# A change to a kernel

A Trainium2 kernel in Tile for eight cores. Each change is traced through the code before it is run; then its result is given, and at the end why.

## The inputs

From the reference program:

~~~python
D_MODEL = 1024
BATCH = 1
SEQ = 256
DEPTH = 1
DEC_BATCH = 1
DEC_SEQ = 256
PAST_LEN = 128
N_MOD = 6
D_SGU = D_MODEL
CHUNK = 128
SGU_HEADS = D_SGU // 128
SGU_HEAD_DIM = D_SGU // SGU_HEADS
D_POOL = D_MODEL
POOL_WINDOWS = (2, 4, 8, 16)
POOL_GROUPS = len(POOL_WINDOWS)
POOL_GROUP_DIM = D_POOL // POOL_GROUPS
N_BRANCH = 2
D_IN = 2 * D_SGU + D_POOL + N_BRANCH * D_MODEL
N_GROUPS = 4
EXPERTS_PER_GROUP = 8
N_EXPERTS = N_GROUPS * EXPERTS_PER_GROUP
TOP_K = 2
D_EXPERT = D_MODEL // 2
EXPERT_BLOCK = 128
ALPHA = (2.0 * DEPTH) ** 0.25
BETA = (8.0 * DEPTH) ** -0.25
LN_EPS = 1e-5
kernel_name = "hybrid_sgu_pool_hmoe_encoder"
_drawn_inputs = setup_float32
def setup_float32(seed: int = 0) -> dict:
    key = jax.random.key(0)
    ks = jax.random.split(key, 32)
    def nrm(k, shape, scale):
        return jax.random.normal(k, shape, jnp.float32) * scale
    L, D = DEPTH, D_MODEL
    return {
        "x_prompt": nrm(ks[0], (BATCH, SEQ, D), 1.0),
        "x_sample": nrm(ks[1], (DEC_BATCH, DEC_SEQ, D), 1.0),
        "c_prompt": nrm(ks[2], (BATCH, D), 1.0),
        "c_sample": nrm(ks[3], (DEC_BATCH, D), 1.0),
        "w_mod": nrm(ks[4], (L, D, N_MOD * D), 0.5 * D ** -0.5),
        "b_mod": nrm(ks[5], (L, N_MOD * D), 0.01),
        "w_in": nrm(ks[6], (L, D, D_IN), D ** -0.5),
        "b_in": nrm(ks[7], (L, D_IN), 0.01),
        "w_spatial": nrm(ks[8], (L, SGU_HEADS, CHUNK, CHUNK), CHUNK ** -0.5),
        "b_spatial": 1.0 + nrm(ks[9], (L, SGU_HEADS, CHUNK), 0.1),
        "sgu_g": 1.0 + nrm(ks[10], (L, D_SGU), 0.05),
        "sgu_b": nrm(ks[11], (L, D_SGU), 0.01),
        "w_pool": nrm(ks[12], (L, POOL_GROUPS, POOL_GROUP_DIM, POOL_GROUP_DIM), POOL_GROUP_DIM ** -0.5),
        "pool_scale": 1.0 + nrm(ks[13], (L, D_POOL), 0.05),
        "w_branch_a": nrm(ks[14], (L, D_SGU, D), D_SGU ** -0.5),
        "w_branch_b": nrm(ks[15], (L, D_POOL, D), D_POOL ** -0.5),
        "w_out": nrm(ks[16], (L, D, D), BETA * D ** -0.5),
        "ln1_g": 1.0 + nrm(ks[17], (L, D), 0.05),
        "ln1_b": nrm(ks[18], (L, D), 0.01),
        "w_router_group": nrm(ks[19], (L, D, N_GROUPS), D ** -0.5),
        "b_router_group": nrm(ks[20], (L, N_GROUPS), 0.01),
        "w_router_expert": nrm(ks[21], (L, D, N_EXPERTS), D ** -0.5),
        "b_router_expert": nrm(ks[22], (L, N_EXPERTS), 0.01),
        "w_exp_gate": nrm(ks[23], (L, N_EXPERTS, D, D_EXPERT), D ** -0.5),
        "w_exp_up": nrm(ks[24], (L, N_EXPERTS, D, D_EXPERT), D ** -0.5),
        "w_exp_down": nrm(ks[25], (L, N_EXPERTS, D_EXPERT, D), BETA * D_EXPERT ** -0.5),
        "ln2_g": 1.0 + nrm(ks[26], (L, D), 0.05),
        "ln2_b": nrm(ks[27], (L, D), 0.01),
    }
def setup_float32(seed=0):
    import zlib
    import numpy as np
    out = dict(_drawn_inputs(seed))
    spreads = {}
    factors = {'b_mod': 8.0,
     'b_in': 8.0,
     'b_spatial': 8.0,
     'sgu_g': 22.994,
     'sgu_b': 64.0,
     'pool_scale': 8.0,
     'ln1_b': 5.219,
     'b_router_group': 57.491,
     'b_router_expert': 51.264,
     'ln2_b': 6.241}
    for name, (base, spread) in spreads.items():
        noise = np.random.default_rng([zlib.crc32(name.encode()), seed]).standard_normal(out[name].shape)
        drawn = base * np.exp(spread * noise) if base else spread * noise
        out[name] = __import__('jax').numpy.asarray(drawn.astype(out[name].dtype))
    for name, factor in factors.items():
        out[name] = (out[name] * factor).astype(out[name].dtype)
    return out
def setup_inputs():
    return {k: jnp.asarray(v).astype(jnp.bfloat16) for k, v in setup_float32(0).items()}
~~~

## The kernel

This version passes the check below. Parts that the changes do not touch are left out, as marked.

~~~python
import numpy as np
import ml_dtypes
import concourse.bass as bass
from concourse import mybir
BF = mybir.dt.bfloat16
F32 = mybir.dt.float32
U32 = mybir.dt.uint32
I32 = mybir.dt.int32
ALU = mybir.AluOpType
ACT = mybir.ActivationFunctionType
AX = mybir.AxisListType
GROUPS = [list(range(8))]
ALL = ("core_a", "core_b", "hbm")
ALPHA = 2.0 ** 0.25
EPS = 1e-5
CAP = 128
SLOTS = 4 * CAP
NMIN = 32
LIM = CAP
def input_shard_spec():
    return {
        "x_prompt": (None, ALL, None),
# ... lines 23 to 32 left out
    }
def _consts():
    p = np.arange(128)
    ident = np.eye(128, dtype=np.float32)
    pair = 0.5 * (p[:, None] % 64 == p[None, :] % 64)
    tri = p[:, None] < p[None, :]
    onesh = np.ones((128, 128), np.float32)
    c1 = np.concatenate([ident, pair, tri, onesh], axis=1).astype(ml_dtypes.bfloat16)
    mt = np.zeros((4, 256, 256), np.float32)
    for gi, w in enumerate((2, 4, 8, 16)):
        for t in range(256):
            lo = max(t - w // 2, 0)
# ... lines 45 to 49 left out
def kernel(tc, ins, outs):
    nc = tc.nc
    PE, DVE, AC, POOL, SP = nc.tensor, nc.vector, nc.scalar, nc.gpsimd, nc.sync
# ... lines 53 to 55 left out
    mt_d = nc.inline_tensor(mt_np, "const_mt")
    import contextlib
    es = contextlib.ExitStack()
    with es:
        es.enter_context(tc.manual_schedule(engines={
            mybir.EngineType.PE, mybir.EngineType.DVE, mybir.EngineType.Activation, mybir.EngineType.Pool, mybir.EngineType.SP}))
        sb = es.enter_context(tc.tile_pool(name="sb", bufs=1))
        psp = es.enter_context(tc.tile_pool(name="ps", bufs=1, space=bass.MemoryType.PSUM))
        SHARE = dict(
            o2="P1", ow="R", x2="R2", y2="R2x", st2="R3",
            xs2="R2x", hT="R3", mT="P2",
            xrec="A", frec="A", dall="C", xg="C", fs="C", aall="D", oh="D", y="D",
            wmod="WM", h2all="WM", win="W2", orec="W2", wout="WO", wlast="WO",
            wpl="P1", h2T="P1", wpT="P2", stm="P2", tA="R", r1="R", r2="R", tB="R2", h2f="R2",
            wbb="R3", iota_s="R3", wba="R4", x1="R4", wpb="R5", wrow="R5", xn="S1", h2b="S1",
            dT="S3", mg="S3", zp="S4", aT="S4", xs="S2", o="S2",
        )
        def T(shape, dt=F32, name=None):
            return sb.tile(list(shape), dt, name=name, tag=SHARE.get(name, name))
        def PS(name, dt=F32, shape=None, tag="ps", bufs=8):
            return psp.tile(shape or ([128, 512] if dt == F32 else [128, 1024]), dt, name=name, tag=tag, bufs=bufs)
        F16 = mybir.dt.float16
        cT = T([128, 2], BF, "cT")
        xt = T([128, 512], BF, "xt")
        c1 = T([128, 512], BF, "c1")
        wmod = T([128, 6144], BF, "wmod")
        ones1 = T([1, 128], BF, "ones1")
        DVE.memset(ones1[:], 1.0)
        actw = T([1, 128], F32, "actw")
        zeros1 = T([1, 128], BF, "zeros1")
        DVE.memset(zeros1[:], 0.0)
        SP.dma_start(out=cT[:, 0:1], in_=ins["c_prompt"].rearrange("o p -> p o"))
        SP.dma_start(out=cT[:, 1:2], in_=ins["c_sample"].rearrange("o p -> p o"))
        for h in range(2):
            for s, nm in enumerate(("x_prompt", "x_sample")):
                (AC if h == 0 else POOL).dma_start(out=xt[h * 64 + s * 32 : h * 64 + s * 32 + 32, :], in_=ins[nm][0, :, h * 512 : (h + 1) * 512])
        AC.dma_start(out=c1[:], in_=c1_d[:, :])
        AC.activation(actw[:], ones1[:], ACT.Gelu_apprx_tanh)
        for i in range(2):
            SP.dma_start(out=wmod[:, 1024 * i : 1024 * i + 1024], in_=ins["w_mod"][0, :, 1024 * i : 1024 * i + 1024])
        win = T([128, 5, 8, 128], BF, "win")
        winv = ins["w_in"][0].rearrange("(k p) (m c) -> m p k c", p=128, m=5)
        def load_win(m, n=4):
            w = 8 // n
            return [SP.dma_start(out=win[:, m, w * i : w * i + w], in_=winv[m][:, w * i : w * i + w, bass.ds(pid * 128, 128)]) for i in range(n)]
        rows = T([64, 128], BF, "rows")
        SP.dma_start(out=rows[0:48, :], in_=ins["b_mod"][0].rearrange("(a b) -> a b", b=128))
        SP.dma_start(out=rows[48:53, :], in_=ins["b_in"][0].rearrange("(m c) -> m c", m=5)[:, bass.ds(pid * 128, 128)])
        SP.dma_start(out=rows[53:61, :], in_=ins["pool_scale"][0].rearrange("(a b) -> a b", b=128))
        rv = T([1, 384], BF, "rv")
        SP.dma_start(out=rv[:, 256:384], in_=ins["b_spatial"][0])
        SP.dma_start(out=rv[:, 0:128], in_=ins["b_in"][0:1, bass.ds(1024 + pid * 128, 128)])
        SP.dma_start(out=rv[:, 128:256], in_=ins["b_in"][0:1, bass.ds(2048 + pid * 128, 128)])
        wsp = T([128, 128], BF, "wsp")
        sgb = T([128, 2, 128], BF, "sgb")
        mt = T([128, 2, 256], BF, "mt")
        wpl = T([128, 4, 2, 256], BF, "wpl")
        wbb = T([128, 8, 128], BF, "wbb")
        wba = T([128, 8, 128], BF, "wba")
        wout = T([128, 8, 1024], BF, "wout")
        lnp = T([128, 4, 512], BF, "lnp")
        wrg = T([128, 2, 16], BF, "wrg")
        wre = T([128, 2, 128], BF, "wre")
        rbr = T([1, 36], BF, "rbr")
        wg, wu, wd = [], [], []
        for e in range(4):
            wg.append(T([128, 2, 4, 512], BF, f"wg{e}")[:])
            if e < 3:
                wu.append(T([128, 2, 4, 512], BF, f"wu{e}")[:])
                wd.append(T([128, 4, 1024], BF, f"wd{e}")[:])
        held = {}
        def later_loads_1():
            r = load_win(0) + load_win(3) + load_win(4)
            SP.dma_start(out=mt[:], in_=mt_d[bass.ds(pid // 2, 1)].rearrange("g p a t -> p (g a) t"))
            SP.dma_start(out=wsp[:], in_=ins["w_spatial"][0, 0])
            SP.dma_start(out=sgb[:, 0], in_=ins["sgu_g"][0:1, :].broadcast_to([128, 128]))
            SP.dma_start(out=sgb[:, 1], in_=ins["sgu_b"][0:1, :].broadcast_to([128, 128]))
            for i in range(8):
                SP.dma_start(out=wmod[:, 2048 + 512 * i : 2560 + 512 * i], in_=ins["w_mod"][0, :, 2048 + 512 * i : 2560 + 512 * i])
            for g in range(4):
                SP.dma_start(out=wpl[:, g], in_=ins["w_pool"][0, g].rearrange("(a p) c -> p a c", p=128))
            for w_, nm in ((wbb, "w_branch_b"), (wba, "w_branch_a")):
                for i in range(4):
                    SP.dma_start(out=w_[:, 2 * i : 2 * i + 2], in_=ins[nm][0].rearrange("(k p) c -> p k c", p=128)[:, 2 * i : 2 * i + 2])
            SP.dma_start(out=wrg[:], in_=ins["w_router_group"][0].rearrange("(h p j) c -> p h (j c)", p=128, j=4))
            SP.dma_start(out=wre[:], in_=ins["w_router_expert"][0].rearrange("(h p j) c -> p h (j c)", p=128, j=4))
            SP.dma_start(out=rbr[:, 0:4], in_=ins["b_router_group"][0:1, :])
            SP.dma_start(out=rbr[:, 4:36], in_=ins["b_router_expert"][0:1, :])
            for k in range(8):
                for c in range(2):
                    SP.dma_start(out=wout[:, k, c * 512 : c * 512 + 512], in_=ins["w_out"][0, k * 128 : (k + 1) * 128, c * 512 : c * 512 + 512])
            for i, nm in enumerate(("ln1_g", "ln1_b", "ln2_g", "ln2_b")):
                for h in range(2):
                    SP.dma_start(out=lnp[h * 64 : (h + 1) * 64, i], in_=ins[nm][0:1, h * 512 : (h + 1) * 512].broadcast_to([64, 512]))
            for e in range(4):
                held[e] = load_gu(wg[e], "w_exp_gate", e)
                if e < 3:
                    load_gu(wu[e], "w_exp_up", e)
                    load_dn(wd[e], e)
            return r
        def load_gu(t_, nm, e):
            v = ins[nm][0][bass.ds(pid + 8 * e, 1)].rearrange("e (h p j) f -> p (e h) (j f)", p=128, j=4)
            tv = t_.rearrange("p h j f -> p h (j f)")
            w = 512 if e == 0 else 1024
            return [SP.dma_start(out=tv[:, h, a : a + w], in_=v[:, h, a : a + w]) for h in range(2) for a in range(0, 2048, w)]
        def load_dn(t_, e):
            v = ins["w_exp_down"][0][bass.ds(pid + 8 * e, 1)].rearrange("e (p c) f -> p (e c f)", c=4)
            tv = t_.rearrange("p c f -> p (c f)")
            w = 512 if e == 0 else 1024
            for a in range(0, 4096, w):
                SP.dma_start(out=tv[:, a : a + w], in_=v[:, a : a + w])
        xrec = T([128, 2, 8, 8, 32], BF, "xrec")
        mod1_rec = T([128, 8, 32], F32, "mod1_rec")
        mod2_rec = T([128, 8, 64], F32, "mod2_rec")
        vrec = T([128, 8, 8], F32, "vrec")
        dall = T([128, 8, 512], BF, "dall")
        aall = T([128, 8, 512], BF, "aall")
        mrec = T([128, 8, 64], BF, "mrec")
        recs = [xrec, mod1_rec, mod2_rec, vrec, dall, aall, mrec]
        es1 = contextlib.ExitStack()
        cc = es1.enter_context(
            tc.collective(replica_groups=GROUPS, shared_outs=[t[:] for t in recs], sems=len(recs) + 1, stream="c1"))
        X_X, X_M1, X_M2, X_V, X_D, X_A, X_MG, X_X2 = range(8)
        def allgather(cc, i, dst, src):
            inc = cc.remote_dma_broadcast_einops(dst, src, remote_sem=cc.sems[i], repeat="R p f -> S p R f")
            cc.wait_inc(cc.sems[i], inc, acquire=[dst])
        def alltoall(cc, i, dst, src):
            inc = cc.remote_dma_broadcast_einops(dst, src, remote_sem=cc.sems[i], rearrange="R p S f -> S p R f")
            cc.wait_inc(cc.sems[i], inc, acquire=[dst])
        ident = c1[:, 0:128]
        tri = c1[:, 256:384]
# ... lines 187 to 195 left out
        sg = [T([128, 4, CAP], BF, f"sg{i}") for i in range(2)]
        up = [T([128, 4, CAP], BF, f"up{i}") for i in range(2)]
# ... lines 198 to 214 left out
        POOL.iota(iota_s[:], pattern=[[1, SLOTS]], base=0, channel_multiplier=0, allow_small_or_imprecise_dtypes=True)
        def warm(n):
            pz = PS("pz")
            for i in range(n):
                PE.matmul(pz[:], ident, c1[:], start=True, stop=True)
        nm_ = T([128, 1], F32, "nm_")
        def nmean2():
            return nm_[:]
        def pair_stats(src, nm, between=None, st=None):
            pm = PS(nm + "_pm")
            PE.matmul(pm[:, 0:2], ones1f[:], epsr[:], start=True, stop=False)
            if st is None:
                st = T([128, 6], F32, nm + "_st")
                DVE.bn_stats(out=st[:], in_=src)
            mv = T([128, 2], F32, nm + "_mv")
            DVE.bn_aggr(out=mv[:], in_=st[:])
            PE.matmul(pm[:, 0:2], pairf[:], mv[:], start=False, stop=True)
            if between is not None:
                between()
            mean = T([128, 2], F32, nm + "_mean")
            DVE.tensor_copy(out=mean[:], in_=pm[:, 0:2])
            dm = T([128, 1], F32, nm + "_dm")
            DVE.tensor_tensor(out=dm[:], in0=mv[:, 0:1], in1=mean[:, 0:1], op=ALU.subtract)
            var = T([128, 1], F32, nm + "_var")
            DVE.scalar_tensor_tensor(out=var[:], in0=dm[:], scalar=dm[:], in1=mean[:, 1:2], op0=ALU.mult, op1=ALU.add)
            rstd = T([128, 1], F32, nm + "_rstd")
            if between is not None:
                DVE.tensor_scalar(out=nm_[:], in0=mean[:, 0:1], scalar1=-1.0, scalar2=None, op0=ALU.mult)
            POOL.tensor_tensor(out=rstd[:], in0=var[:], in1=mhalf[:, 0:1], op=ALU.pow)
            return mean[:, 0:1], rstd[:]
        th = T([128, 2], F32, "th")
        AC.activation(th[:], cT[:], ACT.Tanh, scale=0.5)
        sc_f = T([128, 2], F32, "sc_f")
        silc = T([128, 2], BF, "silc")
        DVE.scalar_tensor_tensor(out=sc_f[:], in0=th[:], scalar=1.0, in1=cT[:], op0=ALU.add, op1=ALU.mult)
        DVE.tensor_scalar(out=silc[:], in0=sc_f[:], scalar1=0.5, scalar2=None, op0=ALU.mult)
        AC.copy(pairf[:], c1[:, 128:256])
        pm1 = PS("mod1_ps")
        for m in range(16):
            PE.matmul(pm1[:, 2 * m : 2 * m + 2], wmod[:, m * 128 : (m + 1) * 128], silc[:], start=True, stop=True)
        mean0, rstd0 = pair_stats(xt[:], "l0")
        part1 = T([128, 32], F32, "part1")
        AC.copy(part1[:], pm1[:, 0:32])
        allgather(cc, X_M1, mod1_rec[:], part1[:])
        xn = T([128, 512], BF, "xn")
        DVE.tensor_scalar(out=xn[:], in0=xt[:], scalar1=mean0, scalar2=rstd0, op0=ALU.subtract, op1=ALU.mult)
        pcol = PS("pcol", BF)
        PE.transpose(pcol[:, 0:61], rows[0:61, :], c1[0:61, 0:61])
        pxt = PS("pxt", BF)
        for j in range(4):
            PE.transpose(pxt[:, j * 128 : (j + 1) * 128], xn[:, j * 128 : (j + 1) * 128], ident)
        xnT = T([128, 2, 8, 32], BF, "xnT")
        DVE.tensor_copy(out=xnT[:].rearrange("p s c t -> p c s t"), in_=pxt[:, 0:512].rearrange("p (c s t) -> p c s t", c=8, s=2))
        col = T([128, 61], F32, "col")
        p1 = AC.copy(col[:], pcol[:, 0:61])
        for d in load_win(1, 2) + load_win(2, 2):
            tc.add_manual_dep(d.ins, p1.ins.name, mybir.DependencyInfo(mybir.DependencyClass.Sync, mybir.DependencyReason.DATA), reason="order")
        bcol = T([128, 2], F32, "bcol")
        AC.mul(bcol[:], col[:, 51:53], 0.5)
        mod1f = T([128, 16, 2], F32, "mod1f")
        DVE.tensor_reduce(out=mod1f[:].rearrange("p a b -> p (a b)"), in_=mod1_rec[:].rearrange("p r c -> p c r"), axis=AX.X, op=ALU.add)
        mod1 = T([128, 2, 2, 8], BF, "mod1")
        for i in range(2):
            for h in range(2):
                DVE.tensor_tensor(out=mod1[:, i].rearrange("p s (j h) -> p h j s", h=2)[:, h], in0=mod1f[:, i * 8 + 4 * h : i * 8 + 4 * h + 4],
                                  in1=col[:, i * 8 + 4 * h : i * 8 + 4 * h + 4].unsqueeze(2).broadcast_to([128, 4, 2]), op=ALU.add)
        xs = T([128, 2, 8, 32], BF, "xs")
        for s in range(2):
            scv = mod1[:, 1, s].unsqueeze(2).broadcast_to([128, 8, 32])
            shv = mod1[:, 0, s].unsqueeze(2).broadcast_to([128, 8, 32])
            DVE.scalar_tensor_tensor(out=xs[:, s], in0=scv, scalar=1.0, in1=xnT[:, s], op0=ALU.add, op1=ALU.mult)
            last = DVE.tensor_tensor(out=xs[:, s], in0=xs[:, s], in1=shv, op=ALU.add)
            allgather(cc, X_X if s == 0 else X_X2, xrec[:, s].rearrange("p r c t -> p r (c t)"), xs[:, s].rearrange("p c t -> p (c t)"))
        DVE.tensor_copy(out=identf[:], in_=ident)
        DVE.tensor_copy(out=ident16[:], in_=ident)
        for d in later_loads_1():
            tc.add_manual_dep(d.ins, last.ins.name, mybir.DependencyInfo(mybir.DependencyClass.Sync, mybir.DependencyReason.DATA), reason="order")
        warm(10)
        gv = T([128, 4, 128], BF, "gv")
        zp = T([128, 4, 128], BF, "zp")
        vst = T([128, 4, 6], F32, "vst")
        vmv = T([128, 4, 2], F32, "vmv")
        for t in range(4):
            ps = PS("pvp")
            for k in range(8):
                for c in range(4):
                    PE.matmul(ps[32 * c : 32 * c + 32, 0:256], xrec[:, t // 2, 4 * (t % 2) + c, 2 * (k % 4) + k // 4, :], win[:, 1:3, k, :], start=(k == 0), stop=False,
                              tile_position=(0, 32 * c))
            for c in range(4):
                PE.matmul(ps[32 * c : 32 * c + 32, 0:256], ones1[:, 0:32], rv[:, 0:256], start=False, stop=True, tile_position=(0, 32 * c))
# ... lines 305 to 310 left out
        gt = T([128, 2, 512], BF, "gt")
        def proj(m):
            ps = PS("pug")
            for s in range(2):
                for k in range(8):
                    PE.matmul(ps[:, s * 256 : (s + 1) * 256], win[:, m, k], xrec[:, s, :, 2 * (k % 4) + k // 4, :], start=(k == 0), stop=(k == 7))
            if m == 0:
                AC.activation(uT[:], ps[:], ACT.Gelu_apprx_tanh, bias=col[:, 48:49])
            else:
                AC.activation(gt[:, m - 3], ps[:], ACT.Tanh, bias=bcol[:, m - 3 : m - 2], scale=0.5)
# ... lines 321 to 326 left out
        DVE.tensor_copy(out=dT[:], in_=pd[:])
# ... lines 328 to 331 left out
        DVE.tensor_copy(out=wsT[:], in_=pws[:, 0:128])
# ... lines 333 to 341 left out
        DVE.tensor_reduce(out=mu[:], in_=vr[:, :, :, 0].rearrange("p r t -> p t r"), axis=AX.X, op=ALU.add)
        DVE.tensor_scalar(out=mu[:], in0=mu[:], scalar1=0.125, scalar2=None, op0=ALU.mult)
        dmu = T([128, 8, 4], F32, "dmu")
        DVE.tensor_tensor(out=dmu[:], in0=vr[:, :, :, 0], in1=mu[:].unsqueeze(1).broadcast_to([128, 8, 4]), op=ALU.subtract)
        DVE.tensor_tensor(out=dmu[:], in0=dmu[:], in1=dmu[:], op=ALU.mult)
        DVE.tensor_tensor(out=dmu[:], in0=dmu[:], in1=vr[:, :, :, 1], op=ALU.add)
        rs = T([128, 4], F32, "rs")
        DVE.tensor_reduce(out=rs[:], in_=dmu[:].rearrange("p r t -> p t r"), axis=AX.X, op=ALU.add)
        DVE.tensor_scalar(out=rs[:], in0=rs[:], scalar1=0.125, scalar2=EPS, op0=ALU.mult, op1=ALU.add)
# ... lines 351 to 355 left out
        DVE.tensor_tensor(out=vln[:], in0=vln[:], in1=sgb[:, 0].unsqueeze(1).broadcast_to([128, 4, 128]), op=ALU.mult)
        DVE.tensor_tensor(out=vln[:], in0=vln[:], in1=sgb[:, 1].unsqueeze(1).broadcast_to([128, 4, 128]), op=ALU.add)
# ... lines 358 to 362 left out
        DVE.tensor_tensor(out=aT[:], in0=pmx[:], in1=uT[:], op=ALU.mult)
# ... lines 364 to 386 left out
        DVE.scalar_tensor_tensor(out=tB[:], in0=gt[:, 1], scalar=1.0, in1=pB[:], op0=ALU.add, op1=ALU.mult)
        mod2f = T([128, 32, 2], F32, "mod2f")
        DVE.tensor_reduce(out=mod2f[:].rearrange("p a b -> p (a b)"), in_=mod2_rec[:].rearrange("p r c -> p c r"), axis=AX.X, op=ALU.add)
        DVE.tensor_tensor(out=mod2f[:], in0=mod2f[:], in1=col[:, 16:48].unsqueeze(2).broadcast_to([128, 32, 2]), op=ALU.add)
        mod2 = T([128, 32, 2], BF, "mod2")
        DVE.tensor_scalar(out=mod2[:, 0:8], in0=mod2f[:, 0:8], scalar1=0.5, scalar2=None, op0=ALU.mult)
        DVE.tensor_copy(out=mod2[:, 8:32], in_=mod2f[:, 8:32])
        DVE.tensor_scalar(out=mod2[:, 16:24], in0=mod2f[:, 16:24], scalar1=1.0, scalar2=None, op0=ALU.add)
        modb = T([128, 4, 512], BF, "modb")
        def bc_mod(i):
            pb = PS("pmb")
            for j in range(4):
                for c in range(4):
                    h, q = c // 2, c % 2
                    PE.matmul(pb[c * 32 : c * 32 + 32, j * 128 : (j + 1) * 128], mod2[:, i * 8 + h * 4 + j, q : q + 1].broadcast_to([128, 32]), ident,
                              start=True, stop=True, tile_position=(0, 32 * c))
            AC.copy(modb[:, i], pb[:])
        pA = PS("pA")
        for k in range(8):
            PE.matmul(pA[:], wba[:, k], aall[:, k], start=(k == 0), stop=(k == 7))
        tA = T([128, 512], BF, "tA")
        DVE.scalar_tensor_tensor(out=tA[:], in0=gt[:, 0], scalar=1.0, in1=pA[:], op0=ALU.add, op1=ALU.mult)
        mg = T([128, 8, 2, 32], BF, "mg")
        DVE.tensor_tensor(out=mg[:].rearrange("p r s t -> p s r t"), in0=tA[:].rearrange("p (s r t) -> p s r t", s=2, r=8),
                          in1=tB[:].rearrange("p (s r t) -> p s r t", s=2, r=8), op=ALU.add)
        alltoall(cc, X_MG, mrec[:], mg[:].rearrange("p r s t -> p r (s t)"))
        es1.close()
        for i in range(4):
            bc_mod(i)
        pt = PS("pt")
        for k in range(8):
            for h in range(2):
                PE.matmul(pt[h * 64 : (h + 1) * 64, :], mrec[:, k], wout[:, k, h * 512 : (h + 1) * 512], start=(k == 0), stop=(k == 7),
                          tile_position=(0, 64 * h))
        wlast = T([128, 2, 4096], BF, "wlast")
        wu.append(wlast[:, 0].rearrange("p (h j f) -> p h j f", h=2, j=4))
        wd.append(wlast[:, 1].rearrange("p (c f) -> p c f", c=4))
        load_gu(wu[3], "w_exp_up", 3)
        load_dn(wd[3], 3)
        h2all = T([128, 4, 1024], BF, "h2all")
        grec = T([128, 4, 32], F32, "grec")
        frec = T([128, 2, 8, 256], BF, "frec")
        orec = T([128, 2, 8, 256], BF, "orec")
        es2 = contextlib.ExitStack()
        cc = es2.enter_context(
            tc.collective(replica_groups=GROUPS, shared_outs=[t[:] for t in (h2all, grec, frec, orec)], sems=6, stream="c2"))
        wr = T([128, 8, 36], BF, "wr")
        AC.copy(wr[:, :, 0:4], wrg[:].rearrange("p h (j c) -> p (h j) c", j=4))
        AC.copy(wr[:, :, 4:36], wre[:].rearrange("p h (j c) -> p (h j) c", j=4))
        pmt = [PS("pmt", BF), PS("pmt", BF)]
        mT = T([128, 2, 4, 128], BF, "mT")
        pbc = PS("pbc")
        BC = T([128, 2, 36], F32, "BC")
        for i in range(2):
# ... lines 441 to 443 left out
            AC.copy(mT[:, i].rearrange("p j t -> p (j t)"), pmt[i][:, 0:512])
        def router_consts():
            for i in range(2):
                for d in range(2):
                    PE.matmul(pbc[d * 64 : (d + 1) * 64, i * 36 : (i + 1) * 36], (ones1 if i else zeros1)[:, 0:64], rbr[:], start=True, stop=False, tile_position=(0, 64 * d))
                for k in range(8):
                    for d in range(2):
                        PE.matmul(pbc[d * 64 : (d + 1) * 64, i * 36 : (i + 1) * 36], mT[:, i, k % 4, (k // 4) * 64 : (k // 4) * 64 + 64], wr[:, k], start=False, stop=(k == 7),
                                  tile_position=(0, 64 * d))
            AC.copy(BC[:].rearrange("p i c -> p (i c)"), pbc[:, 0:72])
            AC.activation(actw[:], ones1[:], ACT.Exp)
        r1 = T([128, 512], F32, "r1")
        DVE.tensor_tensor(out=r1[:], in0=pt[:], in1=modb[:, 0], op=ALU.mult)
        DVE.scalar_tensor_tensor(out=r1[:], in0=xt[:], scalar=ALPHA, in1=r1[:], op0=ALU.mult, op1=ALU.add)
# ... lines 458 to 460 left out
        DVE.scalar_tensor_tensor(out=x1[:], in0=r1[:], scalar=mean1, in1=lnp[:, 0], op0=ALU.subtract, op1=ALU.mult)
        DVE.scalar_tensor_tensor(out=x1[:], in0=x1[:], scalar=rstd1, in1=lnp[:, 1], op0=ALU.mult, op1=ALU.add)
# ... lines 463 to 465 left out
        DVE.scalar_tensor_tensor(out=h2f[:], in0=modb[:, 2], scalar=nmean2(), in1=xs2[:], op0=ALU.mult, op1=ALU.add)
# ... lines 467 to 485 left out
        DVE.scalar_tensor_tensor(out=h2b[:], in0=h2f[:], scalar=rstd2, in1=modb[:, 1], op0=ALU.mult, op1=ALU.add)
# ... lines 487 to 490 left out
        L = T([128, 36], F32, "L")
        DVE.scalar_tensor_tensor(out=L[:], in0=BC[:, 0], scalar=nmean2(), in1=pl[:, 0:36], op0=ALU.mult, op1=ALU.add)
        DVE.scalar_tensor_tensor(out=L[:], in0=L[:], scalar=rstd2, in1=BC[:, 1], op0=ALU.mult, op1=ALU.add)
        DVE.tensor_copy(out=lgp[:, 0:4], in_=L[:, 0:4])
        gm8 = T([128, 8], F32, "gm8")
        DVE.max(out=gm8[:], in_=lgp[:])
        gix = T([128, 8], U32, "gix")
        DVE.max_index(out=gix[:], in_max=gm8[:], in_values=lgp[:])
        gixf = T([128, 1], F32, "gixf")
        DVE.tensor_copy(out=gixf[:], in_=gix[:, 0:1])
        gmask = T([128, 4], F32, "gmask")
        DVE.tensor_scalar(out=gmask[:], in0=iota8[:, 0:4], scalar1=gixf[:], scalar2=None, op0=ALU.is_equal)
        ngm = T([128, 1], F32, "ngm")
        DVE.tensor_scalar(out=ngm[:], in0=gm8[:, 0:1], scalar1=-1.0, scalar2=None, op0=ALU.mult)
# ... lines 505 to 508 left out
        DVE.tensor_tensor(out=les[:], in0=L[:, 4:36].rearrange("p (g e) -> p g e", g=4), in1=gmask[:].unsqueeze(2).broadcast_to([128, 4, 8]), op=ALU.mult)
        lsel = T([128, 8], F32, "lsel")
        DVE.tensor_reduce(out=lsel[:], in_=les[:].rearrange("p g e -> p e g"), axis=AX.X, op=ALU.add)
        t8 = T([128, 8], F32, "t8")
        DVE.max(out=t8[:], in_=lsel[:])
        tix = T([128, 8], U32, "tix")
        DVE.max_index(out=tix[:], in_max=t8[:], in_values=lsel[:])
        tixf = T([128, 2], F32, "tixf")
        DVE.tensor_copy(out=tixf[:], in_=tix[:, 0:2])
        dlt = T([128, 1], F32, "dlt")
        DVE.tensor_tensor(out=dlt[:], in0=t8[:, 1:2], in1=t8[:, 0:1], op=ALU.subtract)
# ... lines 520 to 523 left out
        DVE.scalar_tensor_tensor(out=den[:], in0=e1[:], scalar=1.0, in1=gsum[:], op0=ALU.add, op1=ALU.mult)
        w01 = T([128, 2], F32, "w01")
        DVE.reciprocal(out=w01[:, 0:1], in_=den[:])
        DVE.tensor_tensor(out=w01[:, 1:2], in0=w01[:, 0:1], in1=e1[:], op=ALU.mult)
        g8a = T([128, 8], F32, "g8a")
        DVE.tensor_scalar(out=g8a[:], in0=iota8, scalar1=tixf[:, 0:1], scalar2=w01[:, 0:1], op0=ALU.is_equal, op1=ALU.mult)
        g8b = T([128, 8], F32, "g8b")
        DVE.tensor_scalar(out=g8b[:], in0=iota8, scalar1=tixf[:, 1:2], scalar2=w01[:, 1:2], op0=ALU.is_equal, op1=ALU.mult)
        DVE.tensor_tensor(out=g8a[:], in0=g8a[:], in1=g8b[:], op=ALU.add)
        G = T([128, 4, 8], F32, "G")
        gi = DVE.tensor_tensor(out=G[:], in0=gmask[:].unsqueeze(2).broadcast_to([128, 4, 8]), in1=g8a[:].unsqueeze(1).broadcast_to([128, 4, 8]), op=ALU.mult)
        for d in held[1][:1]:
            tc.add_manual_dep(d.ins, gi.ins.name, mybir.DependencyInfo(mybir.DependencyClass.Sync, mybir.DependencyReason.DATA), reason="order")
# ... lines 537 to 539 left out
        DVE.tensor_copy(out=mine[:], in_=grec[:].rearrange("p r (g e) -> p r g e", g=4)[:, :, :, bass.ds(pid, 1)].rearrange("p r g e -> p r (g e)"))
        msk = T([128, 4, 4], F32, "msk")
        DVE.tensor_scalar(out=msk[:], in0=mine[:], scalar1=0.0, scalar2=None, op0=ALU.is_gt)
        mskb = T([128, 4, 4], BF, "mskb")
        DVE.tensor_copy(out=mskb[:], in_=msk[:])
        wtok = T([128, 4], F32, "wtok")
        DVE.tensor_reduce(out=wtok[:], in_=mine[:], axis=AX.X, op=ALU.add)
# ... lines 547 to 554 left out
        DVE.tensor_scalar(out=cnti[:, 0:4], in0=pp[0:1, 16:20], scalar1=float(NMIN), scalar2=float(max(LIM, NMIN)), op0=ALU.max, op1=ALU.min)
        mk = T([128, 4, 4], F32, "mk")
        DVE.scalar_tensor_tensor(out=mk[:], in0=ppv, scalar=float(LIM), in1=msk[:], op0=ALU.is_lt, op1=ALU.mult)
        sl = T([128, 4, 4], F32, "sl")
        DVE.tensor_tensor(out=sl[:], in0=ppv, in1=iota_e[:].unsqueeze(1).broadcast_to([128, 4, 4]), op=ALU.add)
        DVE.tensor_tensor(out=sl[:], in0=sl[:], in1=mk[:], op=ALU.mult)
        slot = T([128, 4], F32, "slot")
        DVE.tensor_reduce(out=slot[:], in_=sl[:], axis=AX.X, op=ALU.add)
        DVE.tensor_scalar(out=slot[:], in0=slot[:], scalar1=-1.0, scalar2=None, op0=ALU.add)
        cnto = T([1, 8], I32, "cnto")
        cnt = T([1, 1], F32, "cnt")
        AC.copy(cnto[:, 0:4], pp[0:1, 16:20])
        ppS = T([128, 16], F32, "ppS")
        AC.copy(ppS[:], pp[:, 0:16])
        slot16 = T([128, 4], F16, "slot16")
        AC.copy(slot16[:], slot[:])
        whl = T([128, 2, 4], BF, "whl")
        AC.copy(whl[:, 0], wtok[:])
        oh = T([128, 4, SLOTS], BF, "oh")
        for c in range(4):
            DVE.tensor_scalar(out=oh[:, c], in0=iota_s[:], scalar1=slot[:, c : c + 1], scalar2=None, op0=ALU.is_equal)
        DVE.tensor_tensor(out=whl[:, 1], in0=wtok[:], in1=whl[:, 0], op=ALU.subtract)
        DVE.tensor_reduce(out=cnt[:], in_=pp[0:1, 16:20], axis=AX.X, op=ALU.max)
        DVE.tensor_copy(out=cnto[:, 4:5], in_=cnt[:])
        stm = T([128, 4, 512], BF, "stm")
        warm(4)
        why = "clamped to the range when they are written"
        srs = {}
        for eng, et in ((PE, mybir.EngineType.PE), (AC, mybir.EngineType.Activation)):
            _, nv = nc.values_load_multi_w_load_instructions(cnti[0:1, 0:4], engines=[et], min_val=NMIN, max_val=CAP, skip_runtime_bounds_check_because=why)
            srs[eng] = [eng.shape_register(e) for e in range(4)]
            eng.move_shape(srs[eng], [[(1, nv[e])] if eng is PE else [(1, nv[e]), (CAP, 4)] for e in range(4)])
        h2v = h2all[:].rearrange("p c (h m j) -> p c h j m", h=2, j=4)
        xg = T([128, 4, 8, CAP], BF, "xg")
        def gather(e):
            sr, sa = srs[PE][e], srs[AC][e]
            for h in range(2):
                pg = PS("pg")
                for j in range(4):
                    for c in range(4):
                        PE.matmul(pg[:, j * CAP : (j + 1) * CAP].shape_from_register(sr), h2v[:, c, h, j],
                                  oh[:, c, e * CAP : (e + 1) * CAP].shape_from_register(sr), start=(c == 0), stop=(c == 3))
                AC.activation(xg[:, e, 4 * h : 4 * h + 4].shape_from_register(sa), pg[:].rearrange("p (j c) -> p j c", j=4).shape_from_register(sa), ACT.Copy)
        stm = T([128, 4, 512], BF, "stm")
        def scatter_mat():
            psl = PS("psl")
            pwt = PS("pwt")
            pv, wv = (q_[:].rearrange("q (r c p) -> q c r p", c=4, p=16) for q_ in (psl, pwt))
            for c in range(4):
                PE.matmul(pv[:, c], slot16[:, c : c + 1].broadcast_to([128, 128]), ident16[:], start=True, stop=True)
            for c in range(4):
                for i in range(2):
                    PE.matmul(wv[:, c], whl[:, i, c : c + 1].broadcast_to([128, 128]), ident, start=(i == 0), stop=(i == 1))
            wrow = T([128, 512], F32, "wrow")
            AC.copy(wrow[:], pwt[:])
            for e in range(4):
                DVE.scalar_tensor_tensor(out=stm[:, e], in0=psl[:], scalar=iota_p[:, e : e + 1], in1=wrow[:], op0=ALU.is_equal, op1=ALU.mult)
        y = T([128, 4, 1024], BF, "y")
        hids = {}
        hid = [T([128, 4, CAP], BF, f"hid{i}") for i in range(2)]
        def gate_up(e):
            sr, sa = srs[PE][e], srs[AC][e]
            pgt, put = PS("pgt"), PS("put")
            for (p_, w_) in ((pgt, wg[e]), (put, wu[e])):
                wv = w_.rearrange("p h j (m c) -> p h j c m", c=4)
                for f in range(4):
                    for k in range(8):
                        PE.matmul(p_[:, f * CAP : (f + 1) * CAP].shape_from_register(sr), wv[:, k // 4, k % 4, f], xg[:, e, k].shape_from_register(sr),
                                  start=(k == 0), stop=(k == 7))
            pv, uv = (p_[:].rearrange("p (f c) -> p f c", f=4) for p_ in (pgt, put))
            AC.activation(sg[e % 2][:].shape_from_register(sa), pv.shape_from_register(sa), ACT.Silu)
            AC.activation(up[e % 2][:].shape_from_register(sa), uv.shape_from_register(sa), ACT.Copy)
            DVE.tensor_tensor(out=hid[e % 2][:], in0=sg[e % 2][:], in1=up[e % 2][:], op=ALU.mult)
            hids[e] = hid[e % 2]
        def down(e):
            for n in range(2):
                py = PS("py")
                for f in range(4):
                    PE.matmul(py[0:CAP, :], hids[e][:, f], wd[e][:, f, n * 512 : (n + 1) * 512], start=(f == 0), stop=(f == 3))
                if n == 0:
                    DVE.tensor_copy(out=y[:, e, 0:512], in_=py[0:CAP, :])
                else:
                    AC.copy(y[:, e, 512:1024], py[0:CAP, :])
        gather(0)
        gather(1)
        gate_up(0)
        gather(2)
        gather(3)
        gate_up(1)
        down(0)
        scatter_mat()
        gate_up(2)
        down(1)
        gate_up(3)
        down(2)
        fs = T([128, 8, 512], BF, "fs")
        pfs = {}
        def scatter(s, es_):
            if s not in pfs:
                pfs[s] = PS("pf")
            for e in es_:
                for h in range(2):
                    PE.matmul(pfs[s][h * 64 : (h + 1) * 64, :], stm[:, e, s * 64 : (s + 1) * 64], y[:, e, h * 512 : (h + 1) * 512], start=(e == 0), stop=(e == 3),
                              tile_position=(0, 64 * h))
            if es_[-1] == 3:
                if s % 2 == 0:
                    DVE.tensor_copy(out=fs[:, s], in_=pfs[s][:])
                else:
                    AC.copy(fs[:, s], pfs[s][:])
        for s in range(6):
            scatter(s, [0, 1, 2])
        down(3)
        for s in range(6):
            scatter(s, [3])
        for s in range(6, 8):
            scatter(s, [0, 1, 2, 3])
        novf = nc.values_load(cnto[0:1, 4:5], min_val=0, max_val=512)
        with tc.If(novf > LIM):
            for e in range(4):
                ne = nc.values_load(cnto[0:1, e : e + 1], min_val=0, max_val=512)
                with tc.If(ne > LIM):
                    boff = T([128, 1], F32, "boff")
                    DVE.memset(boff[:], float(LIM))
                    with tc.For_i(0, (ne + (CAP - 1 - LIM)) // CAP):
                        tg = T([128, 4], F32, "tg")
                        DVE.tensor_scalar(out=tg[:], in0=ppS[:].rearrange("p (r e) -> p r e", e=4)[:, :, e], scalar1=boff[:], scalar2=1.0, op0=ALU.subtract, op1=ALU.add)
                        DVE.tensor_tensor(out=tg[:], in0=tg[:], in1=msk[:, :, e], op=ALU.mult)
                        DVE.tensor_scalar(out=tg[:], in0=tg[:], scalar1=-1.0, scalar2=None, op0=ALU.add)
                        o2 = T([128, 4, CAP], BF, "o2")
                        ow = T([128, 4, CAP], BF, "ow")
                        for c in range(4):
                            DVE.tensor_scalar(out=o2[:, c], in0=iota_s[:, 0:CAP], scalar1=tg[:, c : c + 1], scalar2=None, op0=ALU.is_equal)
                        for c in range(4):
                            DVE.tensor_scalar(out=ow[:, c], in0=o2[:, c], scalar1=wtok[:, c : c + 1], scalar2=None, op0=ALU.mult)
                        x2 = T([128, 8, CAP], BF, "x2")
                        for h in range(2):
                            pq = PS("pq")
                            for j in range(4):
                                for c in range(4):
                                    PE.matmul(pq[:, j * CAP : (j + 1) * CAP], h2v[:, c, h, j], o2[:, c], start=(c == 0), stop=(c == 3))
                            AC.copy(x2[:, 4 * h : 4 * h + 4].rearrange("p j c -> p (j c)"), pq[:])
                        pq = [PS("pq"), PS("pq")]
                        for (p_, w_) in ((pq[0], wg[e]), (pq[1], wu[e])):
                            wv = w_.rearrange("p h j (m c) -> p h j c m", c=4)
                            for f in range(4):
# ... lines 700 to 714 left out
                        for s in range(8):
                            pf = PS("pf")
                            for h in range(2):
                                PE.matmul(pf[h * 64 : (h + 1) * 64, :], st2[:, s * 64 : (s + 1) * 64], y2[:, h * 512 : (h + 1) * 512], start=True, stop=True, tile_position=(0, 64 * h))
                            DVE.tensor_tensor(out=fs[:, s], in0=pf[:], in1=fs[:, s], op=ALU.add)
                        DVE.tensor_scalar(out=boff[:], in0=boff[:], scalar1=float(CAP), scalar2=None, op0=ALU.add)
        H2 = 256
        for q in range(2):
            alltoall(cc, 2 + q, frec[:, q].rearrange("p r f -> p r f"), fs[:, :, q * H2 : (q + 1) * H2])
        warm(4)
        r2 = T([128, 512], F32, "r2")
        st3 = T([128, 2, 6], F32, "st3")
        for q in range(2):
            cs = slice(q * H2, (q + 1) * H2)
            pF = PS("pF")
            for r in range(8):
                PE.matmul(pF[:, 0:H2], ident, frec[:, q, r], start=(r == 0), stop=(r == 7))
            DVE.tensor_tensor(out=r2[:, cs], in0=pF[:, 0:H2], in1=modb[:, 3, cs], op=ALU.mult)
            DVE.scalar_tensor_tensor(out=r2[:, cs], in0=x1[:, cs], scalar=ALPHA, in1=r2[:, cs], op0=ALU.mult, op1=ALU.add)
            DVE.bn_stats(out=st3[:, q], in_=r2[:, cs])
        mean3, rstd3 = pair_stats(None, "l3", st=st3)
        o = T([128, 2, H2], BF, "o")
        for q in range(2):
            cs = slice(q * H2, (q + 1) * H2)
            DVE.scalar_tensor_tensor(out=r2[:, cs], in0=r2[:, cs], scalar=mean3, in1=lnp[:, 2, cs], op0=ALU.subtract, op1=ALU.mult)
            DVE.scalar_tensor_tensor(out=o[:, q], in0=r2[:, cs], scalar=rstd3, in1=lnp[:, 3, cs], op0=ALU.mult, op1=ALU.add)
            allgather(cc, 4 + q, orec[:, q], o[:, q])
        for q in range(2):
            for s in range(2):
                for h in range(2):
                    eng = SP if h == 0 else AC
                    eng.dma_start(out=outs[s][0].rearrange("(r t) d -> t r d", t=32)[:, :, h * 512 + q * H2 : h * 512 + (q + 1) * H2],
                                  in_=orec[h * 64 + s * 32 : h * 64 + s * 32 + 32, q])
        es2.close()
~~~

## The check

Each version is built for the chip and then run in the instruction-level simulator with its race detector on. The run must end, and the outputs must be finite and agree with the reference within bounds. A version can fail by a data race, a semaphore race, a deadlock, NaN or inf, wrong values, a read of memory that it has not written, or a refusal by the build. The simulator fills memory that was never written with NaN and refuses most reads of bytes that still belong to an earlier tile. Tile gives a tile its slot at its first write; tiles of one tag take their slots in the order in which the code first writes them, while other ready work may be reordered; a deadlock over slots is found when the kernel is built.

## Change 1, to the kernel above

~~~diff
--- before.py
+++ after.py
@@ -62,7 +62,7 @@
         sb = es.enter_context(tc.tile_pool(name="sb", bufs=1))
         psp = es.enter_context(tc.tile_pool(name="ps", bufs=1, space=bass.MemoryType.PSUM))
         SHARE = dict(
-            o2="P1", ow="R", x2="R2", y2="R2x", st2="R3",
+            lnr="WM", o2="P1", ow="R", x2="R2", y2="R2x", st2="R3",
             xs2="R2x", hT="R3", mT="P2",
             xrec="A", frec="A", dall="C", xg="C", fs="C", aall="D", oh="D", y="D",
             wmod="WM", h2all="WM", win="W2", orec="W2", wout="WO", wlast="WO",
@@ -114,6 +114,7 @@
         wba = T([128, 8, 128], BF, "wba")
         wout = T([128, 8, 1024], BF, "wout")
         lnp = T([128, 4, 512], BF, "lnp")
+        lnr = T([1, 4, 1024], BF, "lnr")
         wrg = T([128, 2, 16], BF, "wrg")
         wre = T([128, 2, 128], BF, "wre")
         rbr = T([1, 36], BF, "rbr")
@@ -141,12 +142,11 @@
             SP.dma_start(out=wre[:], in_=ins["w_router_expert"][0].rearrange("(h p j) c -> p h (j c)", p=128, j=4))
             SP.dma_start(out=rbr[:, 0:4], in_=ins["b_router_group"][0:1, :])
             SP.dma_start(out=rbr[:, 4:36], in_=ins["b_router_expert"][0:1, :])
+            for i, nm in enumerate(("ln1_g", "ln1_b", "ln2_g", "ln2_b")):
+                SP.dma_start(out=lnr[:, i], in_=ins[nm][0:1, :])
             for k in range(8):
                 for c in range(2):
                     SP.dma_start(out=wout[:, k, c * 512 : c * 512 + 512], in_=ins["w_out"][0, k * 128 : (k + 1) * 128, c * 512 : c * 512 + 512])
-            for i, nm in enumerate(("ln1_g", "ln1_b", "ln2_g", "ln2_b")):
-                for h in range(2):
-                    SP.dma_start(out=lnp[h * 64 : (h + 1) * 64, i], in_=ins[nm][0:1, h * 512 : (h + 1) * 512].broadcast_to([64, 512]))
             for e in range(4):
                 held[e] = load_gu(wg[e], "w_exp_gate", e)
                 if e < 3:
@@ -252,10 +252,10 @@
         pm1 = PS("mod1_ps")
         for m in range(16):
             PE.matmul(pm1[:, 2 * m : 2 * m + 2], wmod[:, m * 128 : (m + 1) * 128], silc[:], start=True, stop=True)
-        mean0, rstd0 = pair_stats(xt[:], "l0")
         part1 = T([128, 32], F32, "part1")
         AC.copy(part1[:], pm1[:, 0:32])
         allgather(cc, X_M1, mod1_rec[:], part1[:])
+        mean0, rstd0 = pair_stats(xt[:], "l0")
         xn = T([128, 512], BF, "xn")
         DVE.tensor_scalar(out=xn[:], in0=xt[:], scalar1=mean0, scalar2=rstd0, op0=ALU.subtract, op1=ALU.mult)
         pcol = PS("pcol", BF)
@@ -264,7 +264,6 @@
         for j in range(4):
             PE.transpose(pxt[:, j * 128 : (j + 1) * 128], xn[:, j * 128 : (j + 1) * 128], ident)
         xnT = T([128, 2, 8, 32], BF, "xnT")
-        DVE.tensor_copy(out=xnT[:].rearrange("p s c t -> p c s t"), in_=pxt[:, 0:512].rearrange("p (c s t) -> p c s t", c=8, s=2))
         col = T([128, 61], F32, "col")
         p1 = AC.copy(col[:], pcol[:, 0:61])
         for d in load_win(1, 2) + load_win(2, 2):
@@ -273,6 +272,7 @@
         AC.mul(bcol[:], col[:, 51:53], 0.5)
         mod1f = T([128, 16, 2], F32, "mod1f")
         DVE.tensor_reduce(out=mod1f[:].rearrange("p a b -> p (a b)"), in_=mod1_rec[:].rearrange("p r c -> p c r"), axis=AX.X, op=ALU.add)
+        DVE.tensor_copy(out=xnT[:].rearrange("p s c t -> p c s t"), in_=pxt[:, 0:512].rearrange("p (c s t) -> p c s t", c=8, s=2))
         mod1 = T([128, 2, 2, 8], BF, "mod1")
         for i in range(2):
             for h in range(2):
@@ -413,6 +413,11 @@
         es1.close()
         for i in range(4):
             bc_mod(i)
+        for i in range(4):
+            pb = PS("plb")
+            for h in range(2):
+                PE.matmul(pb[h * 64 : (h + 1) * 64, :], ones1[:, 0:64], lnr[:, i, h * 512 : (h + 1) * 512], start=True, stop=True, tile_position=(0, 64 * h))
+            AC.copy(lnp[:, i], pb[:])
         pt = PS("pt")
         for k in range(8):
             for h in range(2):
@@ -612,63 +617,67 @@
         y = T([128, 4, 1024], BF, "y")
         hids = {}
         hid = [T([128, 4, CAP], BF, f"hid{i}") for i in range(2)]
-        def gate_up(e):
-            sr, sa = srs[PE][e], srs[AC][e]
-            pgt, put = PS("pgt"), PS("put")
-            for (p_, w_) in ((pgt, wg[e]), (put, wu[e])):
-                wv = w_.rearrange("p h j (m c) -> p h j c m", c=4)
-                for f in range(4):
-                    for k in range(8):
-                        PE.matmul(p_[:, f * CAP : (f + 1) * CAP].shape_from_register(sr), wv[:, k // 4, k % 4, f], xg[:, e, k].shape_from_register(sr),
-                                  start=(k == 0), stop=(k == 7))
-            pv, uv = (p_[:].rearrange("p (f c) -> p f c", f=4) for p_ in (pgt, put))
-            AC.activation(sg[e % 2][:].shape_from_register(sa), pv.shape_from_register(sa), ACT.Silu)
-            AC.activation(up[e % 2][:].shape_from_register(sa), uv.shape_from_register(sa), ACT.Copy)
+        def gate(e):
+            proj_e(e, wg[e], sg[e % 2], ACT.Silu)
+        def upp(e):
+            proj_e(e, wu[e], up[e % 2], ACT.Copy)
             DVE.tensor_tensor(out=hid[e % 2][:], in0=sg[e % 2][:], in1=up[e % 2][:], op=ALU.mult)
             hids[e] = hid[e % 2]
+        def proj_e(e, w_, dst, fn):
+            sr, sa = srs[PE][e], srs[AC][e]
+            p_ = PS("pgt")
+            wv = w_.rearrange("p h j (m c) -> p h j c m", c=4)
+            for f in range(4):
+                for k in range(8):
+                    PE.matmul(p_[:, f * CAP : (f + 1) * CAP].shape_from_register(sr), wv[:, k // 4, k % 4, f], xg[:, e, k].shape_from_register(sr),
+                              start=(k == 0), stop=(k == 7))
+            AC.activation(dst[:].shape_from_register(sa), p_[:].rearrange("p (f c) -> p f c", f=4).shape_from_register(sa), fn)
         def down(e):
-            for n in range(2):
-                py = PS("py")
-                for f in range(4):
-                    PE.matmul(py[0:CAP, :], hids[e][:, f], wd[e][:, f, n * 512 : (n + 1) * 512], start=(f == 0), stop=(f == 3))
-                if n == 0:
-                    DVE.tensor_copy(out=y[:, e, 0:512], in_=py[0:CAP, :])
+            py = [PS("py"), PS("py")]
+            for f in range(4):
+                for n in range(2):
+                    PE.matmul(py[n][0:CAP, :], hids[e][:, f], wd[e][:, f, n * 512 : (n + 1) * 512], start=(f == 0), stop=(f == 3))
+            DVE.tensor_copy(out=y[:, e, 0:512], in_=py[0][0:CAP, :])
+            AC.copy(y[:, e, 512:1024], py[1][0:CAP, :])
+        fs = T([128, 8, 512], BF, "fs")
+        def scatter(es_):
+            for s in range(8):
+                pf = PS("pf")
+                onto = es_[0] > 0
+                if onto and s % 2 == 1:
+                    PE.matmul(pf[:], ident, fs[:, s], start=True, stop=False)
+                for e in es_:
+                    for h in range(2):
+                        PE.matmul(pf[h * 64 : (h + 1) * 64, :], stm[:, e, s * 64 : (s + 1) * 64], y[:, e, h * 512 : (h + 1) * 512],
+                                  start=(e == es_[0] and not (onto and s % 2 == 1)), stop=(e == es_[-1]), tile_position=(0, 64 * h))
+                if s % 2 == 1:
+                    AC.copy(fs[:, s], pf[:])
+                elif onto:
+                    DVE.tensor_tensor(out=fs[:, s], in0=pf[:], in1=fs[:, s], op=ALU.add)
                 else:
-                    AC.copy(y[:, e, 512:1024], py[0:CAP, :])
+                    DVE.tensor_copy(out=fs[:, s], in_=pf[:])
         gather(0)
         gather(1)
-        gate_up(0)
+        gate(0)
+        upp(0)
         gather(2)
         gather(3)
-        gate_up(1)
+        gate(1)
+        upp(1)
         down(0)
         scatter_mat()
-        gate_up(2)
+        novf = nc.values_load(cnto[0:1, 4:5], min_val=0, max_val=512)
+        gate(2)
         down(1)
-        gate_up(3)
+        upp(2)
+        scatter([0, 1])
+        gate(3)
         down(2)
-        fs = T([128, 8, 512], BF, "fs")
-        pfs = {}
-        def scatter(s, es_):
-            if s not in pfs:
-                pfs[s] = PS("pf")
-            for e in es_:
-                for h in range(2):
-                    PE.matmul(pfs[s][h * 64 : (h + 1) * 64, :], stm[:, e, s * 64 : (s + 1) * 64], y[:, e, h * 512 : (h + 1) * 512], start=(e == 0), stop=(e == 3),
-                              tile_position=(0, 64 * h))
-            if es_[-1] == 3:
-                if s % 2 == 0:
-                    DVE.tensor_copy(out=fs[:, s], in_=pfs[s][:])
-                else:
-                    AC.copy(fs[:, s], pfs[s][:])
-        for s in range(6):
-            scatter(s, [0, 1, 2])
+        upp(3)
+        scatter([2])
         down(3)
-        for s in range(6):
-            scatter(s, [3])
-        for s in range(6, 8):
-            scatter(s, [0, 1, 2, 3])
-        novf = nc.values_load(cnto[0:1, 4:5], min_val=0, max_val=512)
+        scatter([3])
+        warm(4)
         with tc.If(novf > LIM):
             for e in range(4):
                 ne = nc.values_load(cnto[0:1, e : e + 1], min_val=0, max_val=512)
@@ -737,6 +746,8 @@
         for q in range(2):
             cs = slice(q * H2, (q + 1) * H2)
             DVE.scalar_tensor_tensor(out=r2[:, cs], in0=r2[:, cs], scalar=mean3, in1=lnp[:, 2, cs], op0=ALU.subtract, op1=ALU.mult)
+        for q in range(2):
+            cs = slice(q * H2, (q + 1) * H2)
             DVE.scalar_tensor_tensor(out=o[:, q], in0=r2[:, cs], scalar=rstd3, in1=lnp[:, 3, cs], op0=ALU.mult, op1=ALU.add)
             allgather(cc, 4 + q, orec[:, q], o[:, q])
         for q in range(2):
~~~

### Trace

1. The hunks in order.
- SHARE gains `lnr="WM"`, so tag WM holds `wmod`, `lnr`, `h2all`; every other tag is unchanged.
- New tile `lnr` [1,4,1024] bf16.
- In `later_loads_1`, eight broadcast loads of `lnp` go; four SP loads of `lnr` come before `wout`.
- `pair_stats(xt[:], "l0")` moves after the `X_M1` allgather.
- The `xnT` copy moves after the `mod1f` reduce.
- Four `plb` PSUM tiles plus AC copies now fill `lnp`.
- `gate_up` splits into `gate`/`upp` via `proj_e`; `down` takes two `py` tiles at once.
- `fs` is declared earlier, and `scatter` runs in four passes: [0,1], [2], [3], with [0,1] between `upp(2)` and `gate(3)`. The list is in fact three passes.
- `novf` loads earlier; `warm(4)` is added.
- The final loop over q is split in two.

2. `lnr` on WM. It takes 4*1024*2 = 8192 B per partition, inside `wmod`'s 6144*2 = 12288 B, so the tag does not grow. Does its first write wait on something behind it? The slot frees when every `wmod` reader is done: the 16 `pm1` matmuls and the later ones that feed `mod2_rec` (left out, but they precede the printed `mod2f` reduce). The `wmod` columns 2048 to 6143, `wpl`, `wbb` and `wba` are all issued on SP before `lnr`. SP therefore stalls at `lnr` until PE reaches the mod2 matmuls. Could a c1 exchange be queued on SP behind it? In the passing code SP already stalls at `held[1][:1]` until `gi`, which follows every c1 exchange, so those exchanges cannot need SP behind that point. `wout` waits longer, but its first reader is `pt`, after the `plb` matmuls. No cycle here.

3. `plb`. Operands: `ones1[:, 0:64]` is K=1, M=64; `lnr[:, i, h * 512 : (h + 1) * 512]` is [1,512]; the output is 64 partitions by 512 fp32, one whole bank. h=0 writes partitions 0-63 and h=1 writes 64-127, each with `start=True`. The Trainium skill's PSUM page says a first matmul clears bits only over the bank and the quadrants it writes, so h=1 does not disturb h=0. Multiplying by 1.0 and copying to bf16 reproduces the rows exactly. `AC.copy(lnp[:, i], pb[:])` precedes the reads of `lnp[:, 0]` in `x1`. Values match the old broadcasts.

4. `h2all` after `lnr`. It is opened as a shared output in code after the last `plb` matmul; the order on WM is `wmod`, `lnr`, `h2all`, all three first written in code order. Nothing `lnr` needs comes after `h2all`. The handshake by which peers learn that the buffer is ready is not in the printed kernel; it rests on the collective's entry, which receives `h2all` in `shared_outs`.

5. Early moves. `part1` needs only `pm1`, so every core can send M1 without `pair_stats`. If a queue blocks on the M1 wait, the `rstd` pow behind it is late, but no core's M1 send depends on it. `mod1f` reads `mod1_rec`, then `xnT` is copied from `pxt`, then `xs` reads `xnT`: written before read. Live PSUM tiles there are at most `pm1`, `l0_pm`, `pcol`, `pxt`. Only delay can result.

6. Experts. `proj_e(e, wg[e], sg[e % 2], ACT.Silu)` gives 4 f by 8 k matmuls into one bank, as before. `upp` then fills `up` and DVE forms `hid`. For e=2, `hid[0]` is overwritten in `upp(2)` after `down(0)` read it; `down(1)` reads `hid[1]`, and `upp(3)` writes `hid[1]` afterwards. These orders hold. `y` shares D with `oh`: first written in `down(0)`, after `gather(3)`, the last listed use of `oh`. That closes.

7. `fs` and its tag. SHARE has `dall="C", xg="C", fs="C"`, with the pool at `bufs=1`. One slot; the order is `dall`, `xg`, `fs`. `fs` can be given the slot only when every reader of `xg` is done. Who reads `xg` last? `proj_e(3, ...)`: `xg[:, e, k].shape_from_register(sr)` with e=3, in `gate(3)` and in `upp(3)`. In the old code `fs` was first written after `gate_up(3)`, so no reader was left behind. In the new order: `upp(2)`, `scatter([0, 1])`, `gate(3)`, `down(2)`, `upp(3)`. `scatter([0, 1])` contains the first write of `fs`.

8. Following that by hand. `scatter([0, 1])`, s=0: `onto` is False; PE writes `pf` with e=0 and 1, then `DVE.tensor_copy(out=fs[:, s], in_=pf[:])` needs slot C, so it waits on `xg`. s=1: `AC.copy(fs[:, s], pf[:])` waits likewise. s=7: the eighth `pf`, also unevacuated. Tag "ps" has 8 slots, so the eight `pf` tiles take all banks. Could PE pass on to `gate(3)`? Its `PS("pgt")` is a ninth tile and needs some `pf` released, which needs a copy into `fs`. So the `gate(3)` matmuls wait on the copy, the copy waits on slot C, and slot C waits on the `gate(3)` and `upp(3)` matmuls.

9. Would another engine order escape it? All five engines are under `manual_schedule`, so DVE and AC keep code order. Even with a spare bank, `gate(3)`'s activation on AC sits behind `AC.copy(fs[:, 1], ...)`. On DVE, the `hid` product and the `down(2)` evacuation sit behind `fs[:, 0]`. Moving the `fs = T(...)` call earlier is immaterial, since a slot is taken at the first write. The cycle is independent of timing and of data.

10. Remaining places. In later passes odd s reloads through `ident` with `start=True` over 128 partitions, then accumulates with `start=False`; even s adds on DVE with one PSUM input. Sound by values. `novf` reads `cnto[0:1, 4:5]`, written before `gather(0)`. The split final loop finishes each `r2` half in place before its `o` read.

11. Weighing. The WM reuse closes in steps 2 to 4. The early write of `fs` into the slot still held by `xg` forms a certain cycle over slots, which would be found when the kernel is built, before any value is computed. The forecast is a deadlock.

Verdict before the run: it deadlocks (chance of passing: 3 in 100).

### Result

The version deadlocked.

~~~text
concourse.bass_interp.DeadlockException: Deadlock detected!
Tile fs_1206 (needed by I-1621, InstTensorCopy from kernel.py::658) is waiting for a slot of tag 'C' of pool 'sb' (bufs=1); all of that tag's slots are held by xg_1201.
Tile pgt_1664 (needed by I-1665, InstMatmult from kernel.py::632) is waiting for a slot of tag 'ps' of pool 'ps' (bufs=8); all of that tag's slots are held by pf_1616, pf_1622, pf_1628, pf_1634, pf_1640, pf_1646, pf_1652, pf_1658.
If the tiles on a line above must be live at the same time, raise bufs= for their tag or give some of them another tag.
Core 0, ins I-1633, InstTensorCopy from kernel.py::658 deadlocked waiting for instruction I-1621, InstTensorCopy from kernel.py::658 to start in instruction I-1633
Core 0, ins I-1639, InstTensorCopy from kernel.py::654 deadlocked waiting for instruction I-1627, InstTensorCopy from kernel.py::654 to start in instruction I-1639
Core 0, ins I-1645, InstTensorCopy from kernel.py::658 deadlocked waiting for instruction I-1633, InstTensorCopy from kernel.py::658 to start in instruction I-1645
Core 0, ins I-1651, InstTensorCopy from kernel.py::654 deadlocked waiting for instruction I-1639, InstTensorCopy from kernel.py::654 to start in instruction I-1651
Core 0, ins I-1666, InstMatmult from kernel.py::632 deadlocked waiting for instruction I-1665, InstMatmult from kernel.py::632 to start in instruction I-1666
Core 0, ins I-1667, InstMatmult from kernel.py::632 deadlocked waiting for instruction I-1666, InstMatmult from kernel.py::632 to start in instruction I-1667
Core 0, ins I-1669, InstMatmult from kernel.py::632 deadlocked waiting for instruction I-166
~~~

## Trying a fix

Steps 7 and 8 found it: `fs_1206` at I-1621 waits for tag 'C', held by `xg_1201`; `pgt_1664` at I-1665 waits behind eight `pf` tiles. The line `scatter([0, 1])` before `gate(3)` set it off. A repair must place it after `upp(3)`; the message is cut.

~~~diff
--- before.py
+++ after.py
@@ -671,8 +671,8 @@
         down(1)
         upp(2)
-        scatter([0, 1])
         gate(3)
         down(2)
         upp(3)
+        scatter([0, 1])
         scatter([2])
         down(3)
~~~

After `upp(3)` no `xg` reader lies behind the first `fs` write, so tag 'C' frees and each `pf` can be evacuated. All three passes and the split projections stay, and no space is added; a separate 8192-byte tag might not fit. Remaining risk lies in what the deadlock hid: the reload through `ident`, bf16 rounding between passes, the early `novf` load and the rows in `lnr`. All look sound by the trace, so a pass is likely. Chance of passing: 85 in 100.

The patched version passed the check.

The pass confirms that writing `fs` after the last `xg` reads breaks the cycle. The patch cures the fault for the check and adds no wait, though it was not run on a chip. It gives up issuing `scatter([0, 1])` before `gate(3)`; that pass now stands directly before `scatter([2])`. "A repair must place it after `upp(3)`" is too strong: giving `fs` a slot that no later `xg` reader holds would also do, space allowing.

## Why change 1 failed

The rule that decides the case is stated with the check: Tile gives a tile its slot at its first write, and tiles of one tag are first written in code order. With `bufs=1`, a first write therefore waits for every reader of the previous holder. Before the change the first copy into `fs` stood after `down(3)`, behind every `xg` reader, which protected these lines.

On a chip. The build stops while the instructions are being ordered, so no program exists and nothing reaches a chip.

The trace in hindsight. The forecast of a deadlock was right. Steps 7 and 8 decided it and hold. One count in step 1 was wrong, "runs in four passes", and the step corrects itself to three. Step 2 rests on left-out mod2 matmuls, and step 4 leaves the peers' readiness for `h2all` to code that is not printed. The deadlock does not reach those two doubts, but the patched version keeps `lnr="WM"` and passes, which settles them for the check.

To carry over. When a change moves a tile's first write earlier, list the other tiles on its tag and check that, with one slot, no remaining use of the previous holder has to wait for that write, be it through data, the order on an engine or a slot of another tag. A use that stands later in the code but need not wait for the write closes no cycle. Also count whether the PSUM tiles waiting to be copied into it fill their own tag.
